# A change to a kernel

A Trainium2 kernel in Tile for eight cores. Each change is traced through the code before it is run; then its result is given, and at the end why.

## The inputs

From the reference program:

~~~python
D_MODEL = 1024
BATCH = 1
SEQ = 512
DEPTH = 2
D_MIX = D_MODEL
D_A = D_MIX // 2
D_B = D_MIX - D_A
G_A = 8
DG_A = D_A // G_A
H_B = 8
DH_B = D_B // H_B
CHUNK = 128
Q_BLOCK = 128
PROJ_COLS = 2 * D_A + 3 * D_B
PEER_HEADS = 8
PEER_DK = 128
PEER_HALF = PEER_DK // 2
N_KEYS = 128
N_EXPERTS = N_KEYS * N_KEYS
PEER_TOPK = 16
PEER_TOK_BLOCK = 128
EPS = 1e-6
kernel_name = "hybrid_gmlp_stickbreak_peer_adaln"
_drawn_inputs = setup_float32
def setup_float32(seed: int = 0) -> dict:
    key = jax.random.key(0)
    ks = jax.random.split(key, 20)
    f = jnp.float32
    L = DEPTH
    x = jax.random.normal(ks[0], (BATCH, SEQ, D_MODEL), f)
    c = jax.random.normal(ks[1], (BATCH, D_MODEL), f)
    ada_w = jax.random.normal(ks[2], (L, D_MODEL, 6 * D_MODEL), f) * (0.5 * D_MODEL ** -0.5)
    ada_b = jax.random.normal(ks[3], (L, 6 * D_MODEL), f) * 0.02
    norm1_g = 1.0 + 0.02 * jax.random.normal(ks[4], (L, D_MODEL), f)
    norm2_g = 1.0 + 0.02 * jax.random.normal(ks[5], (L, D_MODEL), f)
    w_in = jax.random.normal(ks[6], (L, D_MODEL, PROJ_COLS), f) * D_MODEL ** -0.5
    sgu_w = jax.random.normal(ks[7], (L, G_A, CHUNK, CHUNK), f) * CHUNK ** -0.5
    sgu_b = 1.0 + 0.02 * jax.random.normal(ks[8], (L, G_A, CHUNK), f)
    out_norm_a = 1.0 + 0.02 * jax.random.normal(ks[9], (L, D_A), f)
    out_norm_b = 1.0 + 0.02 * jax.random.normal(ks[10], (L, D_B), f)
    w_out = jax.random.normal(ks[11], (L, D_MIX, D_MODEL), f) * D_MIX ** -0.5
    peer_wq = jax.random.normal(ks[12], (L, D_MODEL, PEER_HEADS * PEER_DK), f) * D_MODEL ** -0.5
    peer_k1 = jax.random.normal(ks[13], (L, N_KEYS, PEER_HALF), f) * PEER_HALF ** -0.5
    peer_k2 = jax.random.normal(ks[14], (L, N_KEYS, PEER_HALF), f) * PEER_HALF ** -0.5
    peer_u = jax.random.normal(ks[15], (L, N_EXPERTS, D_MODEL), f) * D_MODEL ** -0.5
    peer_v = jax.random.normal(ks[16], (L, N_EXPERTS, D_MODEL), f) * PEER_HEADS ** -0.5
    final_g = 1.0 + 0.02 * jax.random.normal(ks[17], (D_MODEL,), f)
    return {"x": x, "c": c, "ada_w": ada_w, "ada_b": ada_b, "norm1_g": norm1_g,
            "norm2_g": norm2_g, "w_in": w_in, "sgu_w": sgu_w, "sgu_b": sgu_b,
            "out_norm_a": out_norm_a, "out_norm_b": out_norm_b, "w_out": w_out,
            "peer_wq": peer_wq, "peer_k1": peer_k1, "peer_k2": peer_k2,
            "peer_u": peer_u, "peer_v": peer_v, "final_g": final_g}
def setup_float32(seed=0):
    import zlib
    import numpy as np
    out = dict(_drawn_inputs(seed))
    spreads = {}
    factors = {'norm1_g': 4.634,
     'norm2_g': 4.761,
     'sgu_b': 8.0,
     'out_norm_a': 6.804,
     'out_norm_b': 6.781,
     'final_g': 2.866}
    for name, (base, spread) in spreads.items():
        noise = np.random.default_rng([zlib.crc32(name.encode()), seed]).standard_normal(out[name].shape)
        drawn = base * np.exp(spread * noise) if base else spread * noise
        out[name] = __import__('jax').numpy.asarray(drawn.astype(out[name].dtype))
    for name, factor in factors.items():
        out[name] = (out[name] * factor).astype(out[name].dtype)
    return out
def setup_inputs():
    return {k: jnp.asarray(v).astype(jnp.bfloat16) for k, v in setup_float32(0).items()}
~~~

## The kernel

This version passes the check below.

~~~python
from concourse import bass, mybir
from concourse.kernels.custom_comms import mesh
F32 = mybir.dt.float32
BF = mybir.dt.bfloat16
HF = mybir.dt.float16
U32 = mybir.dt.uint32
AF = mybir.ActivationFunctionType
ALU = mybir.AluOpType
AX = mybir.AxisListType
CORES = ("core_a", "core_b", "hbm")
GROUPS = [list(range(8))]
EPS = 1e-6
NEG = -3.0e38
RECTS = ((0, 1, 16), (1, 1, 8), (2, 2, 5), (4, 4, 3), (8, 8, 1))
NC = sum(a * b for _, a, b in RECTS)
def input_shard_spec():
    return {
        "c": (None, CORES),
        "ada_w": (None, CORES, None),
        "sgu_w": (None, CORES, None, None),
        "sgu_b": (None, CORES, None),
        "out_norm_a": (None, CORES),
        "out_norm_b": (None, CORES),
        "peer_u": (None, CORES, None),
        "peer_v": (None, CORES, None),
    }
def kernel(tc, ins, outs):
    from contextlib import ExitStack
    with ExitStack() as es:
        _Kernel(tc, ins, outs, es).run()
class _Kernel:
    def __init__(self, tc, ins, outs, es):
        self.tc, self.nc, self.out = tc, tc.nc, outs[0]
        self.i = {k: v for k, v in ins.items()}
        self.sb = es.enter_context(tc.sbuf_pool(name="sb", bufs=1))
        self.ps = es.enter_context(tc.psum_pool(name="ps", bufs=1))
    def t(self, shape, dt, tag, bufs=1):
        return self.sb.tile(shape, dt, name=tag, tag=tag, bufs=bufs)
    def p(self, tag, dt=F32, shape=(128, 512)):
        n = {"m": 3, "u": 2, "v": 2, "g": 1}[tag]
        return self.ps.tile(list(shape), dt, name="ps_" + tag, tag=tag, bufs=n)
    def consts(self):
        nc = self.nc
        g = nc.gpsimd
        def sel(ap, pattern, base, cm, op, fill):
            g.affine_select(out=ap, in_=ap, pattern=pattern, base=base, channel_multiplier=cm, compare_op=op, fill=fill)
        self.ident = self.t([128, 128], BF, "ident")
        nc.vector.memset(self.ident[:], 1.0)
        sel(self.ident[:], [[-1, 128]], 0, 1, ALU.is_equal, 0.0)
        self.ones = self.t([128, 128], BF, "ones")
        nc.vector.memset(self.ones[:], 1.0)
        self.onesn = self.t([128, 128], BF, "onesn")
        nc.vector.memset(self.onesn[:], -1.0)
        self.trin = self.t([128, 128], BF, "trin")
        nc.vector.memset(self.trin[:], -1.0)
        sel(self.trin[:], [[-1, 128]], 0, 1, ALU.is_gt, 0.0)
        self.iota2 = self.t([128, 128, 2], BF, "iota2")
        g.iota(self.iota2[:], pattern=[[1, 128], [0, 2]], base=0, channel_multiplier=0, allow_small_or_imprecise_dtypes=True)
        self.iotac = self.t([128, NC], F32, "iotac")
        g.iota(self.iotac[:], pattern=[[1, NC]], base=0, channel_multiplier=0, allow_small_or_imprecise_dtypes=True)
        self.maskh = self.t([128, 4], BF, "maskh")
        nc.vector.memset(self.maskh[:], 1.0)
        sel(self.maskh[:], [[-32, 4]], 0, 1, ALU.is_ge, 0.0)
        sel(self.maskh[:], [[32, 4]], 31, -1, ALU.is_ge, 0.0)
        self.r32 = self.t([128, 32], BF, "r32")
        nc.vector.memset(self.r32[:], 0.0)
        for h in range(4):
            sel(self.r32[:], [[-1, 32]], -32 * h, 1, ALU.not_equal, 1.0)
        self.eps = self.t([128, 1], F32, "eps")
        nc.vector.memset(self.eps[:], EPS)
    def load_params(self):
        nc, i = self.nc, self.i
        p1 = self.t([45, 128], BF, "p1")
        d = nc.sync.dma_start
        d(out=p1[44:45, :], in_=i["c"][:, :])
        d(out=p1[0:16, :], in_=i["norm1_g"][:, :].rearrange("l (k p) -> (l k) p", p=128))
        d(out=p1[16:32, :], in_=i["norm2_g"][:, :].rearrange("l (k p) -> (l k) p", p=128))
        d(out=p1[32:40, :], in_=i["final_g"][:].rearrange("(k p) -> k p", p=128))
        d(out=p1[40:42, 0:64], in_=i["out_norm_a"][:, :])
        d(out=p1[40:42, 64:128], in_=i["out_norm_b"][:, :])
        d(out=p1[42:44, :], in_=i["sgu_b"][:, 0, :])
        p2 = self.t([96, 128], BF, "p2")
        d(out=p2[:], in_=i["ada_b"][:, :].rearrange("l (k p) -> (l k) p", p=128))
        ps = self.p("m", BF, (128, 1024))
        nc.tensor.transpose(ps[:, 0:45], p1[:], self.ident[0:45, 0:45])
        nc.tensor.transpose(ps[:, 64:160], p2[:], self.ident[0:96, 0:96])
        self.par = self.t([128, 45], F32, "par")
        self.adab = self.t([128, 96], F32, "adab")
        nc.vector.tensor_copy(self.par[:], ps[:, 0:45])
        nc.vector.tensor_copy(self.adab[:], ps[:, 64:160])
        c = self.par[:, 44:45]
        e = self.t([128, 1], F32, "ce")
        nc.scalar.activation(e[:], c, AF.Exp, scale=-1.0)
        nc.vector.tensor_scalar(e[:], e[:], 1.0, None, ALU.add)
        nc.vector.reciprocal(e[:], e[:])
        self.cact = self.t([128, 1], HF, "cact")
        nc.vector.tensor_tensor(self.cact[:], e[:], c, ALU.mult)
    def load_x(self):
        nc = self.nc
        pid = nc.sync.partition_id()
        self.xT = []
        for b in range(2):
            xo = self.t([32, 1024], BF, "xo", 1)
            nc.sync.dma_start(out=xo[:], in_=self.i["x"][0, bass.ds(pid * 32 + 256 * b, 32), :])
            ps = self.p("m", BF, (128, 1024))
            for k in range(8):
                nc.tensor.transpose(ps[:, 32 * k:32 * k + 32], xo[:, 128 * k:128 * k + 128], self.ident[0:32, 0:32])
            xT = self.t([128, 8, 32], F32, "xT", 4)
            nc.vector.tensor_copy(xT[:].rearrange("p k t -> p (k t)"), ps[:, 0:256])
            self.xT.append(xT)
    def load_ada(self, l):
        nc = self.nc
        parts = []
        for q in range(4):
            a = self.t([128, 1536], BF, "w4", 4)
            nc.sync.dma_start(out=a[:], in_=self.i["ada_w"][l, :, 1536 * q:1536 * q + 1536])
            parts.append(a)
        return parts
    def mods(self, l, halves):
        nc = self.nc
        ps = self.p("m")
        for n in range(48):
            a = halves[n // 12]
            o = (n % 12) * 128
            nc.tensor.matmul(ps[:, n:n + 1], lhsT=a[:, o:o + 128], rhs=self.cact[:], start=True, stop=True)
        mp = self.t([128, 48], F32, "modp", 2)
        nc.vector.tensor_copy(mp[:], ps[:, 0:48])
        ma = self.t([128, 8, 48], F32, "moda", 1)
        mesh.tile_mesh_allgather_device(self.tc, ma[:], mp[:], "R p f -> S p R f", replica_groups=GROUPS)
        m = self.t([128, 6, 8], F32, f"mod{l}")
        mf = m[:].rearrange("p j k -> p (j k)")
        nc.vector.tensor_reduce(mf, ma[:].rearrange("p r c -> p c r"), AX.X, ALU.add)
        nc.vector.tensor_tensor(mf, mf, self.adab[:, 48 * l:48 * l + 48], ALU.add)
        a1 = self.t([128, 8], F32, f"a1_{l}")
        a2 = self.t([128, 8], F32, f"a2_{l}")
        nc.vector.scalar_tensor_tensor(a1[:], m[:, 1, :], 1.0, self.par[:, 8 * l:8 * l + 8], ALU.add, ALU.mult)
        nc.vector.scalar_tensor_tensor(a2[:], m[:, 4, :], 1.0, self.par[:, 16 + 8 * l:24 + 8 * l], ALU.add, ALU.mult)
        self.mod[l], self.a1[l], self.a2[l] = m, a1, a2
    def load_win(self, l):
        nc = self.nc
        pid = nc.sync.partition_id()
        w = self.t([128, 8, 5, 64], BF, "win", 1)
        src = self.i["w_in"][l, :, :].rearrange("(k p) (f r c) -> p k f (r c)", p=128, f=5, c=64)
        for slot, f in enumerate((0, 1, 4, 2, 3)):
            nc.sync.dma_start(out=w[:, :, slot, :], in_=src[:, :, f, bass.ds(pid * 64, 64)])
        self.win[l] = w
    def load_small(self):
        nc = self.nc
        self.wc, self.kk = [], []
        for l in range(2):
            s = self.t([128, 128], BF, "sguw", 2)
            nc.sync.dma_start(out=s[:], in_=self.i["sgu_w"][l, 0, :, :])
            nc.gpsimd.affine_select(out=s[:], in_=s[:], pattern=[[-1, 128]], base=0, channel_multiplier=1, compare_op=ALU.is_ge, fill=0.0)
            k = self.t([128, 128], BF, "knat", 2)
            nc.sync.dma_start(out=k[:, 0:64], in_=self.i["peer_k1"][l, :, :])
            nc.sync.dma_start(out=k[:, 64:128], in_=self.i["peer_k2"][l, :, :])
            ps = self.p("m", BF, (128, 1024))
            nc.tensor.transpose(ps[:, 0:128], s[:], self.ident[:])
            nc.tensor.transpose(ps[:, 128:256], k[:], self.ident[:])
            w = self.t([128, 128], BF, f"wc{l}")
            kt = self.t([128, 128], BF, f"kk{l}")
            nc.vector.tensor_copy(w[:], ps[:, 0:128])
            nc.vector.tensor_copy(kt[:], ps[:, 128:256])
            self.wc.append(w)
            self.kk.append(kt)
    def load_sq(self, name, l):
        nc = self.nc
        w = self.t([128, 8, 1024], BF, name, 1)
        s = self.i[name][l, :, :]
        for q in range(8):
            if name == "w_out":
                nc.sync.dma_start(out=w[0:64, q, :], in_=s[64 * q:64 * q + 64, :])
                nc.sync.dma_start(out=w[64:128, q, :], in_=s[512 + 64 * q:576 + 64 * q, :])
            else:
                nc.sync.dma_start(out=w[:, q, :], in_=s[128 * q:128 * q + 128, :])
        return w
    def load_u(self, l):
        nc = self.nc
        self.UT[l] = []
        for e in range(16):
            un = self.t([128, 1024], BF, "unat", 2)
            nc.sync.dma_start(out=un[:], in_=self.i["peer_u"][l, 128 * e:128 * e + 128, :])
            ps = self.p("m", BF, (128, 1024))
            for k in range(8):
                nc.tensor.transpose(ps[:, 128 * k:128 * k + 128], un[:, 128 * k:128 * k + 128], self.ident[:])
            ut = self.t([128, 8, 128], BF, "UT", 16)
            if e % 2 == 0:
                nc.vector.tensor_copy(ut[:].rearrange("p k e -> p (k e)"), ps[:])
            else:
                nc.scalar.copy(ut[:].rearrange("p k e -> p (k e)"), ps[:])
            self.UT[l].append(ut)
    def load_v(self, l):
        nc = self.nc
        self.V[l] = []
        for e in range(16):
            v = self.t([128, 1024], BF, "V", 16)
            nc.sync.dma_start(out=v[:], in_=self.i["peer_v"][l, 128 * e:128 * e + 128, :])
            self.V[l].append(v)
    def rstd(self, out, in_, n):
        nc = self.nc
        pp, s = in_.start_partition(), in_.shape[0]
        nc.scalar.activation(out, in_, AF.Ln, bias=self.eps[pp:pp + s, :], scale=1.0 / n)
        nc.scalar.activation(out, out, AF.Exp, scale=-0.5)
    def norm(self, xT, a, sh, out):
        nc = self.nc
        sq = self.t([128, 256], BF, "nsq", 1)
        nc.scalar.square(sq[:], xT[:].rearrange("p k t -> p (k t)"))
        ps = self.p("m")
        for k in range(8):
            nc.tensor.matmul(ps[:, 0:32], lhsT=self.ones[:], rhs=sq[:, 32 * k:32 * k + 32], start=k == 0, stop=k == 7)
        r = self.t([128, 32], F32, "nr", 2)
        self.rstd(r[:], ps[:, 0:32], 1024.0)
        tmp = self.t([128, 8, 32], F32, "ntmp", 2)
        nc.vector.tensor_tensor(tmp[:], xT[:], r[:].unsqueeze(1).to_broadcast([128, 8, 32]), ALU.mult)
        ab = a.unsqueeze(2).to_broadcast([128, 8, 32])
        if sh is None:
            nc.vector.tensor_tensor(out, tmp[:], ab, ALU.mult)
            return
        nc.vector.tensor_tensor(tmp[:], tmp[:], ab, ALU.mult)
        nc.vector.tensor_tensor(out, tmp[:], sh.unsqueeze(2).to_broadcast([128, 8, 32]), ALU.add)
    def gather(self, hT, tag):
        H = self.t([128, 8, 8, 32], HF, "H", 3)
        mesh.tile_mesh_allgather_device(self.tc, H[:], hT[:], "R p k t -> S p k R t", replica_groups=GROUPS)
        return H
    def pre(self, l, b):
        hT = self.t([128, 8, 32], HF, "hT", 2)
        self.norm(self.xT[b], self.a1[l][:], self.mod[l][:, 0, :], hT[:])
        self.H[b] = self.gather(hT, "H")
    def mix(self, l, b):
        nc = self.nc
        H, win = self.H[b], self.win[l]
        if b == 0:
            self.kT = self.t([64, 512], HF, "kT", 2)
            self.vb = []
        ps = self.p("m")
        for k in range(8):
            nc.tensor.matmul(ps[:, 0:256], lhsT=win[:, k, 3:5, :], rhs=H[:, k, :, :], start=k == 0, stop=k == 7)
        qT = self.t([64, 256], HF, "qT", 2)
        nc.scalar.mul(qT[:], ps[0:64, 0:256], 0.125)
        nc.vector.tensor_copy(self.kT[:, 256 * b:256 * b + 256], ps[64:128, 0:256])
        pt = self.p("m")
        for tt in range(2):
            for k in range(8):
                nc.tensor.matmul(pt[:, 192 * tt:192 * tt + 192], lhsT=H[:, k, 4 * tt:4 * tt + 4, :], rhs=win[:, k, 0:3, :],
                                 start=k == 0, stop=k == 7)
        ptv = pt[:, 0:384].rearrange("p (t c) -> p t c", t=2)
        vb = self.t([128, 2, 64], HF, "vb", 4)
        nc.vector.tensor_copy(vb[:], ptv[:, :, 128:192])
        self.vb += [vb[:, 0, :], vb[:, 1, :]]
        uv = self.t([128, 2, 128], F32, "uv", 1)
        nc.scalar.activation(uv[:], ptv[:, :, 0:128], AF.Gelu_apprx_tanh)
        ymix = self.t([128, 256], HF, "ymix", 2)
        ptab, ltab = [], []
        for jp in range(b + 1):
            diag = jp == b
            w = 384 if diag else 512
            zp = self.p("m")
            for j in (0, 1):
                t0 = 128 if diag and j else 0
                nc.tensor.matmul(zp[:, 256 * j:256 * j + 256 - t0], lhsT=self.kT[:, 256 * jp + 128 * j:256 * jp + 128 * j + 128],
                                 rhs=qT[:, t0:256], start=True, stop=True)
            ab = self.t([128, 512], F32, "att_a", 1)
            nc.scalar.activation(ab[:, 0:w], zp[:, 0:w], AF.Abs)
            nc.scalar.activation(ab[:, 0:w], ab[:, 0:w], AF.Exp, scale=-1.0)
            nc.scalar.activation(ab[:, 0:w], ab[:, 0:w], AF.Ln, bias=1.0)
            sp = self.t([128, 512], BF, "att_sp", 2)
            nc.vector.scalar_tensor_tensor(sp[:, 0:w], zp[:, 0:w], 0.0, ab[:, 0:w], ALU.max, ALU.add)
            ls = self.t([128, 512], BF, "att_ls", 2)
            nc.vector.scalar_tensor_tensor(ls[:, 0:w], zp[:, 0:w], 0.0, ab[:, 0:w], ALU.min, ALU.subtract)
            if diag:
                self.causal(sp, 0.0)
                self.causal(ls, -1.0e30)
            ptab.append(sp)
            ltab.append(ls)
        aT = []
        for jp in range(b + 1):
            diag = jp == b
            w = 384 if diag else 512
            pp = self.p("m")
            for j in (0, 1):
                t0 = 128 if diag and j else 0
                o = pp[:, 256 * j:256 * j + 256 - t0]
                terms = [(self.trin, ptab[jp][:, 256 * j:256 * j + 256 - t0], t0)]
                for j2 in range(2 * jp + j + 1, 2 * b + 2):
                    u0 = 128 if j2 == 2 * b + 1 else 0
                    c0 = 256 * (j2 % 2)
                    terms.append((self.onesn, ptab[j2 // 2][:, c0:c0 + 256 - u0], u0))
                nc.tensor.matmul(o, lhsT=self.ident[:], rhs=ltab[jp][:, 256 * j:256 * j + 256 - t0], start=True, stop=False)
                for n, (wt, rh, u0) in enumerate(terms):
                    nc.tensor.matmul(pp[:, 256 * j + u0 - t0:256 * j + 256 - t0], lhsT=wt[:], rhs=rh, start=False,
                                     stop=n == len(terms) - 1)
            a = self.t([128, 512], HF, "att_p", 2)
            nc.scalar.activation(a[:, 0:w], pp[:, 0:w], AF.Exp)
            aT.append(a)
        yp = self.p("m")
        for j in range(2 * b + 2):
            t0 = 128 if j == 2 * b + 1 else 0
            c0 = 256 * (j % 2)
            nc.tensor.matmul(yp[64:128, t0:256], lhsT=self.vb[j], rhs=aT[j // 2][:, c0:c0 + 256 - t0],
                             start=j == 0, stop=j == 2 * b + 1)
        sq = self.t([128, 256], BF, "ysq", 1)
        nc.scalar.square(sq[64:128, :], yp[64:128, 0:256])
        sp2 = self.p("m")
        nc.tensor.matmul(sp2[64:128, 0:256], lhsT=self.ones[64:128, 0:64], rhs=sq[64:128, :], start=True, stop=True)
        ry = self.t([128, 256], F32, "ry", 1)
        self.rstd(ry[64:128, :], sp2[64:128, 0:256], 64.0)
        nc.vector.scalar_tensor_tensor(ymix[64:128, :], yp[64:128, 0:256], self.par[64:128, 40 + l:41 + l], ry[64:128, :],
                                       ALU.mult, ALU.mult)
        st = self.t([128, 2, 6], F32, "bnst", 2)
        mv = self.t([128, 2, 2], F32, "bnmv", 2)
        for tt in range(2):
            nc.vector.bn_stats(st[:, tt, :], uv[:, tt, 64:128])
            nc.vector.bn_aggr(mv[:, tt, :], st[:, tt, :])
        rv = self.t([128, 2], F32, "rv", 2)
        self.rstd(rv[:], mv[:, :, 1], 1.0)
        vn = self.t([128, 2, 64], BF, "vn", 2)
        for tt in range(2):
            nc.vector.tensor_scalar(vn[:, tt, :], uv[:, tt, 64:128], mv[:, tt, 0:1], rv[:, tt:tt + 1], ALU.subtract, ALU.mult)
        sg = self.p("m")
        nc.tensor.matmul(sg[:, 0:128], lhsT=self.wc[l][:], rhs=vn[:].rearrange("p t c -> p (t c)"), start=True, stop=True)
        ya = self.t([128, 2, 64], F32, "ya", 1)
        nc.vector.scalar_tensor_tensor(ya[:], sg[:, 0:128].rearrange("p (t c) -> p t c", t=2), self.par[:, 42 + l:43 + l],
                                       uv[:, :, 0:64], ALU.add, ALU.mult)
        ysq = self.t([128, 2, 64], F32, "yasq", 1)
        nc.vector.tensor_tensor(ysq[:], ya[:], ya[:], ALU.mult)
        ss = self.t([128, 2], F32, "yass", 2)
        nc.vector.tensor_reduce(ss[:], ysq[:], AX.X, ALU.add)
        ra = self.t([128, 2], F32, "ra", 2)
        self.rstd(ra[:], ss[:], 64.0)
        yn = self.t([128, 2, 64], BF, "yn", 2)
        nc.vector.tensor_tensor(yn[:], ya[:], ra[:].unsqueeze(2).to_broadcast([128, 2, 64]), ALU.mult)
        tp = self.p("m", BF, (128, 1024))
        for tt in range(2):
            nc.tensor.transpose(tp[0:64, 128 * tt:128 * tt + 128], yn[:, tt, :], self.ident[:])
        nc.vector.tensor_scalar(ymix[0:64, :], tp[0:64, 0:256], self.par[0:64, 40 + l:41 + l], None, ALU.mult)
        Y = self.t([128, 8, 32], HF, "Y", 2)
        mesh.tile_mesh_alltoall_device(self.tc, Y[:], ymix[:].rearrange("p (r t) -> p r t", r=8), "R p S f -> S p R f",
                                       replica_groups=GROUPS)
        self.Y[b] = Y
    def causal(self, tl, fill):
        for c0 in (0, 256):
            self.nc.gpsimd.affine_select(out=tl[:, c0:c0 + 128], in_=tl[:, c0:c0 + 128], pattern=[[1, 128]], base=0,
                                         channel_multiplier=-1, compare_op=ALU.is_gt, fill=fill)
    def post(self, l, b):
        nc = self.nc
        Y = self.Y[b]
        ps = self.p("m")
        for k in range(8):
            for r in range(8):
                nc.tensor.matmul(ps[:, 32 * k:32 * k + 32], lhsT=self.wout[:, r, 128 * k:128 * k + 128], rhs=Y[:, r, :],
                                 start=r == 0, stop=r == 7)
        self.residual(b, ps, self.mod[l][:, 2, :])
        hT = self.t([128, 8, 32], HF, "h2T", 2)
        self.norm(self.xT[b], self.a2[l][:], self.mod[l][:, 3, :], hT[:])
        self.h2T[b] = hT
        self.H2[b] = self.gather(hT, "H2")
    def residual(self, b, ps, gate):
        nc = self.nc
        tmp = self.t([128, 8, 32], F32, "ntmp", 2)
        nc.vector.tensor_tensor(tmp[:], ps[:, 0:256].rearrange("p (k t) -> p k t", k=8),
                                gate.unsqueeze(2).to_broadcast([128, 8, 32]), ALU.mult)
        x2 = self.t([128, 8, 32], F32, "xT", 4)
        nc.vector.tensor_tensor(x2[:], tmp[:], self.xT[b][:], ALU.add)
        self.xT[b] = x2
    def router(self, l, b):
        nc = self.nc
        v = nc.vector
        hT = self.h2T[b]
        ps = self.p("m")
        for h in range(8):
            for k in range(8):
                nc.tensor.matmul(ps[:, 32 * h:32 * h + 32], lhsT=self.wq[:, k, 128 * h:128 * h + 128], rhs=hT[:, k, :],
                                 start=k == 0, stop=k == 7)
        qT = self.t([128, 256], HF, "rq", 1)
        nc.scalar.copy(qT[:], ps[:, 0:256])
        S = []
        for w in range(2):
            sp = self.p("m")
            for h in range(8):
                hp, g = h % 4, h // 4
                nc.tensor.matmul(sp[32 * hp:32 * hp + 32, 128 * g:128 * g + 128], lhsT=qT[64 * w:64 * w + 64, 32 * h:32 * h + 32],
                                 rhs=self.kk[l][64 * w:64 * w + 64, :], start=True, stop=True, tile_position=(64 * w, 32 * hp))
            s = self.t([128, 2, 128], F32, "rs", 2)
            nc.scalar.copy(s[:].rearrange("p g n -> p (g n)"), sp[:, 0:256])
            S.append(s)
        vals = self.t([128, 2, 2, 16], F32, "rv16", 2)
        idx = self.t([128, 2, 2, 16], U32, "ri16", 2)
        for g in range(2):
            for w in range(2):
                self.top16(vals[:, w, g, :], idx[:, w, g, :], S[w][:, g, :], 128)
        idf = self.t([128, 2, 2, 16], F32, "rif", 2)
        v.tensor_copy(idf[:], idx[:])
        v.tensor_scalar(idf[:, 0], idf[:, 0], 128.0, None, ALU.mult)
        cand = self.t([128, 2, NC], F32, "cand", 1)
        cidx = self.t([128, 2, NC], F32, "cidx", 1)
        off = 0
        for j, n1, n2 in RECTS:
            for dst, src in ((cand, vals), (cidx, idf)):
                v.tensor_tensor(dst[:, :, off:off + n1 * n2].rearrange("p g (a b) -> p g a b", a=n1),
                                src[:, 0, :, j:j + n1].unsqueeze(3).to_broadcast([128, 2, n1, n2]),
                                src[:, 1, :, 0:n2].unsqueeze(2).to_broadcast([128, 2, n1, n2]), ALU.add)
            off += n1 * n2
        top = self.t([128, 2, 16], F32, "ctop", 2)
        pos = self.t([128, 2, 16], U32, "cpos", 2)
        for g in range(2):
            self.top16(top[:, g, :], pos[:, g, :], cand[:, g, :], NC)
        posf = self.t([128, 2, 16], F32, "cposf", 2)
        v.tensor_copy(posf[:], pos[:])
        ci = self.t([128, 2, 16], F32, "ci", 2)
        for g in range(2):
            eq = self.t([128, 16, NC], F32, "w4", 4)
            v.tensor_tensor(eq[:], posf[:, g, :].unsqueeze(2).to_broadcast([128, 16, NC]),
                            self.iotac[:].unsqueeze(1).to_broadcast([128, 16, NC]), ALU.is_equal)
            v.tensor_tensor(eq[:], eq[:], cidx[:, g, :].unsqueeze(1).to_broadcast([128, 16, NC]), ALU.mult)
            v.tensor_reduce(ci[:, g, :], eq[:], AX.X, ALU.add)
        ciu = self.t([128, 2, 16], U32, "ciu", 2)
        v.tensor_copy(ciu[:], ci[:])
        i12 = self.t([128, 2, 2, 16], U32, "i12", 2)
        v.tensor_single_scalar(i12[:, 0], ciu[:], 7, ALU.logical_shift_right)
        v.tensor_single_scalar(i12[:, 1], ciu[:], 127, ALU.bitwise_and)
        qgk = self.t([128, 3, 2, 16], BF, "qgk", 2)
        v.tensor_copy(qgk[:, 1:3], i12[:])
        ex = self.t([128, 2, 16], F32, "ex", 2)
        v.tensor_tensor(ex[:], top[:], top[:, :, 0:1].to_broadcast([128, 2, 16]), ALU.subtract)
        nc.scalar.activation(ex[:], ex[:], AF.Exp)
        es = self.t([128, 2], F32, "es", 2)
        v.tensor_reduce(es[:], ex[:], AX.X, ALU.add)
        v.reciprocal(es[:], es[:])
        v.tensor_tensor(qgk[:, 0], ex[:], es[:].unsqueeze(2).to_broadcast([128, 2, 16]), ALU.mult)
        E = self.t([128, 6, 4, 16], BF, "E", 1)
        v.tensor_tensor(E[:], qgk[:].rearrange("p q g k -> p (q g) k").unsqueeze(2).to_broadcast([128, 6, 4, 16]),
                        self.maskh[:].unsqueeze(1).unsqueeze(3).to_broadcast([128, 6, 4, 16]), ALU.mult)
        tp = self.p("m")
        for q in range(3):
            for g in range(2):
                nc.tensor.matmul(tp[64 * g:64 * g + 64, 32 * q:32 * q + 32], lhsT=E[:, 2 * q + g, :, :], rhs=self.r32[:],
                                 start=True, stop=True, tile_position=(0, 64 * g))
        hk = self.t([128, 3, 32], BF, "hk", 2)
        v.tensor_copy(hk[:].rearrange("p q t -> p (q t)"), tp[:, 0:96])
        sh = [128, 8, 128, 2]
        Gs = self.t([128, 128, 32], BF, "Gs", 1)
        for th in range(2):
            hv = hk[:, :, 16 * th:16 * th + 16].rearrange("p q (a b) -> p q a b", b=2)
            oh = []
            for q in (1, 2):
                o = self.t(sh, BF, "w4", 4)
                v.tensor_tensor(o[:], self.iota2[:].unsqueeze(1).to_broadcast(sh), hv[:, q].unsqueeze(2).to_broadcast(sh),
                                ALU.is_equal)
                oh.append(o)
            v.tensor_tensor(oh[0][:], oh[0][:], hv[:, 0].unsqueeze(2).to_broadcast(sh), ALU.mult)
            for tq in range(4):
                pg = self.p("g")
                for n in range(4):
                    tk = 4 * tq + n
                    nc.tensor.matmul(pg[:, 128 * n:128 * n + 128], lhsT=oh[1][:, tk // 2, :, tk % 2],
                                     rhs=oh[0][:, tk // 2, :, tk % 2], start=True, stop=True)
                t0 = 16 * th + 4 * tq
                dst = Gs[:, :, t0:t0 + 4].rearrange("p i t -> p t i")
                src = pg[:].rearrange("p (t i) -> p t i", t=4)
                if tq % 2:
                    v.tensor_copy(dst, src)
                else:
                    nc.scalar.copy(dst, src)
        Gr = self.t([128, 16, 8, 32], BF, "Gr", 1)
        gs = Gs[:].rearrange("p (r i) t -> p r i t", r=8)
        for q in range(2):
            mesh.tile_mesh_alltoall_device(self.tc, Gr[:, 8 * q:8 * q + 8], gs[:, :, 8 * q:8 * q + 8, :], "R p S i t -> S p i R t",
                                           replica_groups=GROUPS)
        self.Gr[b] = Gr
    def top16(self, vals, idx, src, n):
        v = self.nc.vector
        tmp = self.t([128, 128], F32, "t16", 2)
        v.max(vals[:, 0:8], src)
        v.max_index(idx[:, 0:8], vals[:, 0:8], src)
        v.match_replace(tmp[:, 0:n], vals[:, 0:8], src, NEG)
        v.max(vals[:, 8:16], tmp[:, 0:n])
        v.max_index(idx[:, 8:16], vals[:, 8:16], tmp[:, 0:n])
    def up(self, l, b):
        nc = self.nc
        H2 = self.H2[b]
        A = [self.t([128, 4, 256], BF, "A", 4) for _ in range(4)]
        for ep in range(8):
            ps = self.p("u")
            for s in range(2):
                for k in range(8):
                    nc.tensor.matmul(ps[:, 256 * s:256 * s + 256], lhsT=self.UT[l][2 * ep + s][:, k, :], rhs=H2[:, k, :, :],
                                     start=k == 0, stop=k == 7)
            nc.scalar.activation(A[ep // 2][:, 2 * (ep % 2):2 * (ep % 2) + 2, :].rearrange("p e t -> p (e t)"), ps[:],
                                 AF.Gelu_apprx_tanh)
        self.A[b] = A
    def down(self, l, b):
        nc = self.nc
        A, Gr = self.A[b], self.Gr[b]
        for q in range(4):
            nc.vector.tensor_tensor(A[q][:], A[q][:], Gr[:, 4 * q:4 * q + 4, :, :].rearrange("p i r t -> p i (r t)"), ALU.mult)
        ys = self.t([128, 8, 256], BF, "w4", 4)
        for kp in range(4):
            ps = self.p("v")
            for s in range(2):
                k = 2 * kp + s
                for e in range(16):
                    nc.tensor.matmul(ps[:, 256 * s:256 * s + 256], lhsT=self.V[l][e][:, 128 * k:128 * k + 128],
                                     rhs=A[e // 4][:, e % 4, :], start=e == 0, stop=e == 15)
            dst = ys[:, 2 * kp:2 * kp + 2, :].rearrange("p k t -> p (k t)")
            src = ps[:]
            if kp % 2:
                nc.vector.tensor_copy(dst, src)
            else:
                nc.scalar.copy(dst, src)
        yr = self.t([128, 8, 8, 32], BF, "yr", 1)
        mesh.tile_mesh_alltoall_device(self.tc, yr[:], ys[:].rearrange("p k (r t) -> p k r t", r=8), "R p k S t -> S p R k t",
                                       replica_groups=GROUPS)
        ps = self.p("m")
        for r in range(8):
            nc.tensor.matmul(ps[:, 0:256], lhsT=self.ident[:], rhs=yr[:, r, :, :], start=r == 0, stop=r == 7)
        self.residual(b, ps, self.mod[l][:, 5, :])
    def fin(self, b):
        nc = self.nc
        y = self.t([128, 8, 32], BF, "hT", 2)
        self.norm(self.xT[b], self.par[:, 32:40], None, y[:])
        ps = self.p("m", BF, (128, 1024))
        for k in range(8):
            nc.tensor.transpose(ps[0:32, 128 * k:128 * k + 128], y[:, k, :], self.ident[:])
        yo = self.t([32, 1024], BF, "xo", 1)
        nc.vector.tensor_copy(yo[:], ps[0:32, :])
        ya = self.t([32, 8, 1024], BF, ("peer_wq", "w_out")[b], 1)
        mesh.tile_mesh_allgather_device(self.tc, ya[:], yo[:], "R p f -> S p R f", replica_groups=GROUPS)
        nc.sync.dma_start(out=self.out[0, 256 * b:256 * b + 256, :].rearrange("(r p) d -> p r d", p=32), in_=ya[:])
    def run(self):
        self.mod, self.a1, self.a2 = {}, {}, {}
        self.win, self.UT, self.V = {}, {}, {}
        self.H, self.H2, self.h2T, self.Y, self.Gr, self.A = {}, {}, {}, {}, {}, {}
        self.consts()
        self.load_params()
        ada = self.load_ada(0)
        self.load_x()
        self.mods(0, ada)
        self.load_win(0)
        self.load_small()
        self.pre(0, 0)
        self.pre(0, 1)
        self.mods(1, self.load_ada(1))
        self.wout = self.load_sq("w_out", 0)
        self.mix(0, 0)
        self.load_u(0)
        self.wq = self.load_sq("peer_wq", 0)
        self.post(0, 0)
        self.load_v(0)
        self.router(0, 0)
        self.mix(0, 1)
        self.post(0, 1)
        self.up(0, 0)
        self.router(0, 1)
        self.load_win(1)
        self.wout = self.load_sq("w_out", 1)
        self.wq = self.load_sq("peer_wq", 1)
        self.down(0, 0)
        self.pre(1, 0)
        self.mix(1, 0)
        self.post(1, 0)
        self.up(0, 1)
        self.load_u(1)
        self.router(1, 0)
        self.down(0, 1)
        self.load_v(1)
        self.pre(1, 1)
        self.mix(1, 1)
        self.post(1, 1)
        self.up(1, 0)
        self.router(1, 1)
        self.down(1, 0)
        self.fin(0)
        self.up(1, 1)
        self.down(1, 1)
        self.fin(1)
~~~

## The check

Each version is built for the chip and then run in the instruction-level simulator with its race detector on. The run must end, and the outputs must be finite and agree with the reference within bounds. A version can fail by a data race, a semaphore race, a deadlock, NaN or inf, wrong values, a read of memory that it has not written, or a refusal by the build. The simulator fills memory that was never written with NaN and refuses most reads of bytes that still belong to an earlier tile. Tile gives a tile its slot at its first write; tiles of one tag take their slots in the order in which the code first writes them, while other ready work may be reordered; a deadlock over slots is found when the kernel is built.

## Change 1, to the kernel above

~~~diff
--- before.py
+++ after.py
@@ -10,9 +10,8 @@
 CORES = ("core_a", "core_b", "hbm")
 GROUPS = [list(range(8))]
 EPS = 1e-6
+LNEXP = "natural_log_exp_and_others"
 NEG = -3.0e38
-RECTS = ((0, 1, 16), (1, 1, 8), (2, 2, 5), (4, 4, 3), (8, 8, 1))
-NC = sum(a * b for _, a, b in RECTS)
 def input_shard_spec():
     return {
         "c": (None, CORES),
@@ -56,8 +55,10 @@
         sel(self.trin[:], [[-1, 128]], 0, 1, ALU.is_gt, 0.0)
         self.iota2 = self.t([128, 128, 2], BF, "iota2")
         g.iota(self.iota2[:], pattern=[[1, 128], [0, 2]], base=0, channel_multiplier=0, allow_small_or_imprecise_dtypes=True)
-        self.iotac = self.t([128, NC], F32, "iotac")
-        g.iota(self.iotac[:], pattern=[[1, NC]], base=0, channel_multiplier=0, allow_small_or_imprecise_dtypes=True)
+        self.iotac = self.t([128, 16], BF, "iotac")
+        g.iota(self.iotac[:], pattern=[[1, 16]], base=0, channel_multiplier=0, allow_small_or_imprecise_dtypes=True)
+        self.cand = self.t([128, 2, 7, 16], F32, "cand")
+        nc.vector.memset(self.cand[:], NEG)
         self.maskh = self.t([128, 4], BF, "maskh")
         nc.vector.memset(self.maskh[:], 1.0)
         sel(self.maskh[:], [[-32, 4]], 0, 1, ALU.is_ge, 0.0)
@@ -97,10 +98,10 @@
         nc.vector.tensor_tensor(self.cact[:], e[:], c, ALU.mult)
     def load_x(self):
         nc = self.nc
-        pid = nc.sync.partition_id()
+        pid = self.pid
         self.xT = []
         for b in range(2):
-            xo = self.t([32, 1024], BF, "xo", 1)
+            xo = self.t([32, 1024], BF, "A", 1)
             nc.sync.dma_start(out=xo[:], in_=self.i["x"][0, bass.ds(pid * 32 + 256 * b, 32), :])
             ps = self.p("m", BF, (128, 1024))
             for k in range(8):
@@ -125,7 +126,7 @@
             nc.tensor.matmul(ps[:, n:n + 1], lhsT=a[:, o:o + 128], rhs=self.cact[:], start=True, stop=True)
         mp = self.t([128, 48], F32, "modp", 2)
         nc.vector.tensor_copy(mp[:], ps[:, 0:48])
-        ma = self.t([128, 8, 48], F32, "moda", 1)
+        ma = self.t([128, 8, 48], F32, "w4", 4)
         mesh.tile_mesh_allgather_device(self.tc, ma[:], mp[:], "R p f -> S p R f", replica_groups=GROUPS)
         m = self.t([128, 6, 8], F32, f"mod{l}")
         mf = m[:].rearrange("p j k -> p (j k)")
@@ -138,7 +139,7 @@
         self.mod[l], self.a1[l], self.a2[l] = m, a1, a2
     def load_win(self, l):
         nc = self.nc
-        pid = nc.sync.partition_id()
+        pid = self.pid
         w = self.t([128, 8, 5, 64], BF, "win", 1)
         src = self.i["w_in"][l, :, :].rearrange("(k p) (f r c) -> p k f (r c)", p=128, f=5, c=64)
         for slot, f in enumerate((0, 1, 4, 2, 3)):
@@ -178,16 +179,17 @@
         nc = self.nc
         self.UT[l] = []
         for e in range(16):
-            un = self.t([128, 1024], BF, "unat", 2)
+            un = self.t([128, 1024], BF, "unat", 3)
             nc.sync.dma_start(out=un[:], in_=self.i["peer_u"][l, 128 * e:128 * e + 128, :])
             ps = self.p("m", BF, (128, 1024))
             for k in range(8):
                 nc.tensor.transpose(ps[:, 128 * k:128 * k + 128], un[:, 128 * k:128 * k + 128], self.ident[:])
             ut = self.t([128, 8, 128], BF, "UT", 16)
-            if e % 2 == 0:
-                nc.vector.tensor_copy(ut[:].rearrange("p k e -> p (k e)"), ps[:])
+            dst = ut[:].rearrange("p k e -> p (k e)")
+            if e % 2:
+                nc.vector.tensor_copy(dst, ps[:])
             else:
-                nc.scalar.copy(ut[:].rearrange("p k e -> p (k e)"), ps[:])
+                nc.scalar.copy(dst, ps[:])
             self.UT[l].append(ut)
     def load_v(self, l):
         nc = self.nc
@@ -248,7 +250,7 @@
         nc.vector.tensor_copy(vb[:], ptv[:, :, 128:192])
         self.vb += [vb[:, 0, :], vb[:, 1, :]]
         uv = self.t([128, 2, 128], F32, "uv", 1)
-        nc.scalar.activation(uv[:], ptv[:, :, 0:128], AF.Gelu_apprx_tanh)
+        self.gelu_exp(uv[:], ptv[:, :, 0:128])
         ymix = self.t([128, 256], HF, "ymix", 2)
         ptab, ltab = [], []
         for jp in range(b + 1):
@@ -337,6 +339,16 @@
         mesh.tile_mesh_alltoall_device(self.tc, Y[:], ymix[:].rearrange("p (r t) -> p r t", r=8), "R p S f -> S p R f",
                                        replica_groups=GROUPS)
         self.Y[b] = Y
+    def gelu_exp(self, out, z):
+        nc = self.nc
+        a = self.t([128, 2, 128], F32, "ge_a", 1)
+        nc.scalar.activation(a[:], z, AF.Square, scale=0.044715 ** 0.5)
+        nc.vector.scalar_tensor_tensor(a[:], a[:], 1.0, z, ALU.add, ALU.mult)
+        nc.vector.tensor_scalar(a[:], a[:], -50.0, None, ALU.max)
+        nc.scalar.activation(a[:], a[:], AF.Exp, scale=-1.5957691216057308)
+        nc.vector.tensor_scalar(a[:], a[:], 1.0, None, ALU.add)
+        nc.vector.reciprocal(a[:], a[:])
+        nc.vector.tensor_tensor(out, z, a[:], ALU.mult)
     def causal(self, tl, fill):
         for c0 in (0, 256):
             self.nc.gpsimd.affine_select(out=tl[:, c0:c0 + 128], in_=tl[:, c0:c0 + 128], pattern=[[1, 128]], base=0,
@@ -388,38 +400,35 @@
         for g in range(2):
             for w in range(2):
                 self.top16(vals[:, w, g, :], idx[:, w, g, :], S[w][:, g, :], 128)
-        idf = self.t([128, 2, 2, 16], F32, "rif", 2)
+        idf = self.t([128, 2, 2, 16], BF, "rif", 2)
         v.tensor_copy(idf[:], idx[:])
-        v.tensor_scalar(idf[:, 0], idf[:, 0], 128.0, None, ALU.mult)
-        cand = self.t([128, 2, NC], F32, "cand", 1)
-        cidx = self.t([128, 2, NC], F32, "cidx", 1)
-        off = 0
-        for j, n1, n2 in RECTS:
-            for dst, src in ((cand, vals), (cidx, idf)):
-                v.tensor_tensor(dst[:, :, off:off + n1 * n2].rearrange("p g (a b) -> p g a b", a=n1),
-                                src[:, 0, :, j:j + n1].unsqueeze(3).to_broadcast([128, 2, n1, n2]),
-                                src[:, 1, :, 0:n2].unsqueeze(2).to_broadcast([128, 2, n1, n2]), ALU.add)
-            off += n1 * n2
+        cand = self.cand
+        v.tensor_tensor(cand[:, :, 0:4, :], vals[:, 0, :, 0:4].unsqueeze(3).to_broadcast([128, 2, 4, 16]),
+                        vals[:, 1].unsqueeze(2).to_broadcast([128, 2, 4, 16]), ALU.add)
+        v.tensor_tensor(cand[:, :, 4:7, 4:16], vals[:, 0, :, 4:16].unsqueeze(2).to_broadcast([128, 2, 3, 12]),
+                        vals[:, 1, :, 0:3].unsqueeze(3).to_broadcast([128, 2, 3, 12]), ALU.add)
         top = self.t([128, 2, 16], F32, "ctop", 2)
         pos = self.t([128, 2, 16], U32, "cpos", 2)
         for g in range(2):
-            self.top16(top[:, g, :], pos[:, g, :], cand[:, g, :], NC)
-        posf = self.t([128, 2, 16], F32, "cposf", 2)
-        v.tensor_copy(posf[:], pos[:])
-        ci = self.t([128, 2, 16], F32, "ci", 2)
-        for g in range(2):
-            eq = self.t([128, 16, NC], F32, "w4", 4)
-            v.tensor_tensor(eq[:], posf[:, g, :].unsqueeze(2).to_broadcast([128, 16, NC]),
-                            self.iotac[:].unsqueeze(1).to_broadcast([128, 16, NC]), ALU.is_equal)
-            v.tensor_tensor(eq[:], eq[:], cidx[:, g, :].unsqueeze(1).to_broadcast([128, 16, NC]), ALU.mult)
-            v.tensor_reduce(ci[:, g, :], eq[:], AX.X, ALU.add)
-        ciu = self.t([128, 2, 16], U32, "ciu", 2)
-        v.tensor_copy(ciu[:], ci[:])
-        i12 = self.t([128, 2, 2, 16], U32, "i12", 2)
-        v.tensor_single_scalar(i12[:, 0], ciu[:], 7, ALU.logical_shift_right)
-        v.tensor_single_scalar(i12[:, 1], ciu[:], 127, ALU.bitwise_and)
+            self.top16(top[:, g, :], pos[:, g, :], cand[:, g, :, :].rearrange("p a b -> p (a b)"), 112)
+        ab = self.t([128, 4, 2, 16], U32, "pab", 1)
+        v.tensor_scalar(ab[:, 0], pos[:], 4, 3, ALU.logical_shift_right, ALU.bitwise_and)
+        v.tensor_single_scalar(ab[:, 1], pos[:], 15, ALU.bitwise_and)
+        v.tensor_single_scalar(ab[:, 2], pos[:], 6, ALU.logical_shift_right)
+        v.tensor_tensor(ab[:, 3], ab[:, 0], ab[:, 1], ALU.bitwise_xor)
+        v.tensor_tensor(ab[:, 3], ab[:, 3], ab[:, 2], ALU.mult)
+        v.tensor_tensor(ab[:, 0:2], ab[:, 0:2], ab[:, 3].unsqueeze(1).to_broadcast([128, 2, 2, 16]), ALU.bitwise_xor)
+        jj = self.t([128, 2, 32], BF, "pjj", 1)
+        v.tensor_copy(jj[:], ab[:, 0:2].rearrange("p w g k -> p w (g k)"))
         qgk = self.t([128, 3, 2, 16], BF, "qgk", 2)
-        v.tensor_copy(qgk[:, 1:3], i12[:])
+        for w in range(2):
+            eq = self.t([128, 2, 16, 16], BF, "peq", 1)
+            ef = eq[:].rearrange("p g k j -> p (g k) j")
+            v.tensor_tensor(ef, self.iotac[:].unsqueeze(1).to_broadcast([128, 32, 16]),
+                            jj[:, w].unsqueeze(2).to_broadcast([128, 32, 16]), ALU.is_equal)
+            v.tensor_tensor(eq[:], eq[:], idf[:, w].unsqueeze(2).to_broadcast([128, 2, 16, 16]), ALU.mult)
+            with nc.allow_low_precision("one nonzero term, an integer below 128"):
+                v.tensor_reduce(qgk[:, 1 + w].rearrange("p g k -> p (g k)"), ef, AX.X, ALU.add)
         ex = self.t([128, 2, 16], F32, "ex", 2)
         v.tensor_tensor(ex[:], top[:], top[:, :, 0:1].to_broadcast([128, 2, 16]), ALU.subtract)
         nc.scalar.activation(ex[:], ex[:], AF.Exp)
@@ -447,7 +456,10 @@
                 v.tensor_tensor(o[:], self.iota2[:].unsqueeze(1).to_broadcast(sh), hv[:, q].unsqueeze(2).to_broadcast(sh),
                                 ALU.is_equal)
                 oh.append(o)
-            v.tensor_tensor(oh[0][:], oh[0][:], hv[:, 0].unsqueeze(2).to_broadcast(sh), ALU.mult)
+            for z in range(4):
+                e = v if th == 0 else nc.gpsimd
+                e.tensor_tensor(oh[0][:, 2 * z:2 * z + 2], oh[0][:, 2 * z:2 * z + 2],
+                                hv[:, 0, 2 * z:2 * z + 2].unsqueeze(2).to_broadcast([128, 2, 128, 2]), ALU.mult)
             for tq in range(4):
                 pg = self.p("g")
                 for n in range(4):
@@ -457,7 +469,7 @@
                 t0 = 16 * th + 4 * tq
                 dst = Gs[:, :, t0:t0 + 4].rearrange("p i t -> p t i")
                 src = pg[:].rearrange("p (t i) -> p t i", t=4)
-                if tq % 2:
+                if tq == 1:
                     v.tensor_copy(dst, src)
                 else:
                     nc.scalar.copy(dst, src)
@@ -478,21 +490,28 @@
     def up(self, l, b):
         nc = self.nc
         H2 = self.H2[b]
-        A = [self.t([128, 4, 256], BF, "A", 4) for _ in range(4)]
+        A = self.t([128, 16, 256], BF, "A", 1)
         for ep in range(8):
             ps = self.p("u")
             for s in range(2):
                 for k in range(8):
                     nc.tensor.matmul(ps[:, 256 * s:256 * s + 256], lhsT=self.UT[l][2 * ep + s][:, k, :], rhs=H2[:, k, :, :],
                                      start=k == 0, stop=k == 7)
-            nc.scalar.activation(A[ep // 2][:, 2 * (ep % 2):2 * (ep % 2) + 2, :].rearrange("p e t -> p (e t)"), ps[:],
-                                 AF.Gelu_apprx_tanh)
+            dst = A[:, 2 * ep:2 * ep + 2, :].rearrange("p e t -> p (e t)")
+            if ep % 2:
+                nc.vector.tensor_copy(dst, ps[:])
+            else:
+                nc.scalar.copy(dst, ps[:])
+        last = nc.scalar.activation(A[:], A[:], AF.Gelu_apprx_tanh)
+        with self.tc.issue_after(last.ins):
+            nc.scalar.preload_act_table_set(LNEXP)
         self.A[b] = A
     def down(self, l, b):
         nc = self.nc
         A, Gr = self.A[b], self.Gr[b]
         for q in range(4):
-            nc.vector.tensor_tensor(A[q][:], A[q][:], Gr[:, 4 * q:4 * q + 4, :, :].rearrange("p i r t -> p i (r t)"), ALU.mult)
+            a4 = A[:, 4 * q:4 * q + 4, :]
+            nc.vector.tensor_tensor(a4, a4, Gr[:, 4 * q:4 * q + 4, :, :].rearrange("p i r t -> p i (r t)"), ALU.mult)
         ys = self.t([128, 8, 256], BF, "w4", 4)
         for kp in range(4):
             ps = self.p("v")
@@ -500,7 +519,7 @@
                 k = 2 * kp + s
                 for e in range(16):
                     nc.tensor.matmul(ps[:, 256 * s:256 * s + 256], lhsT=self.V[l][e][:, 128 * k:128 * k + 128],
-                                     rhs=A[e // 4][:, e % 4, :], start=e == 0, stop=e == 15)
+                                     rhs=A[:, e, :], start=e == 0, stop=e == 15)
             dst = ys[:, 2 * kp:2 * kp + 2, :].rearrange("p k t -> p (k t)")
             src = ps[:]
             if kp % 2:
@@ -521,12 +540,14 @@
         ps = self.p("m", BF, (128, 1024))
         for k in range(8):
             nc.tensor.transpose(ps[0:32, 128 * k:128 * k + 128], y[:, k, :], self.ident[:])
-        yo = self.t([32, 1024], BF, "xo", 1)
+        yo = self.t([32, 1024], BF, "A", 1)
         nc.vector.tensor_copy(yo[:], ps[0:32, :])
         ya = self.t([32, 8, 1024], BF, ("peer_wq", "w_out")[b], 1)
         mesh.tile_mesh_allgather_device(self.tc, ya[:], yo[:], "R p f -> S p R f", replica_groups=GROUPS)
         nc.sync.dma_start(out=self.out[0, 256 * b:256 * b + 256, :].rearrange("(r p) d -> p r d", p=32), in_=ya[:])
     def run(self):
+        self.pid = self.nc.sync.partition_id()
+        self.nc.scalar.preload_act_table_set(LNEXP)
         self.mod, self.a1, self.a2 = {}, {}, {}
         self.win, self.UT, self.V = {}, {}, {}
         self.H, self.H2, self.h2T, self.Y, self.Gr, self.A = {}, {}, {}, {}, {}, {}
@@ -537,37 +558,37 @@
         self.mods(0, ada)
         self.load_win(0)
         self.load_small()
+        self.wout = self.load_sq("w_out", 0)
+        self.wq = self.load_sq("peer_wq", 0)
         self.pre(0, 0)
         self.pre(0, 1)
-        self.mods(1, self.load_ada(1))
-        self.wout = self.load_sq("w_out", 0)
         self.mix(0, 0)
-        self.load_u(0)
-        self.wq = self.load_sq("peer_wq", 0)
         self.post(0, 0)
-        self.load_v(0)
         self.router(0, 0)
         self.mix(0, 1)
         self.post(0, 1)
+        self.load_u(0)
+        self.load_v(0)
+        self.mods(1, self.load_ada(1))
+        self.load_win(1)
         self.up(0, 0)
         self.router(0, 1)
-        self.load_win(1)
         self.wout = self.load_sq("w_out", 1)
         self.wq = self.load_sq("peer_wq", 1)
         self.down(0, 0)
         self.pre(1, 0)
         self.mix(1, 0)
         self.post(1, 0)
+        self.router(1, 0)
         self.up(0, 1)
         self.load_u(1)
-        self.router(1, 0)
         self.down(0, 1)
         self.load_v(1)
         self.pre(1, 1)
         self.mix(1, 1)
         self.post(1, 1)
+        self.router(1, 1)
         self.up(1, 0)
-        self.router(1, 1)
         self.down(1, 0)
         self.fin(0)
         self.up(1, 1)
~~~

### Trace

1. Hunks in order.
 - Constants: `LNEXP` added; `RECTS` and `NC` removed.
 - `consts`: `iotac` becomes 16 bf16 columns; a persistent `self.cand` [128, 2, 7, 16] is filled with `NEG`.
 - `load_x`: shared `self.pid`; `xo` moves to tag "A", one buffer.
 - `mods`: `ma` moves to tag "w4".
 - `load_win`: shared `self.pid`.
 - `load_u`: "unat" goes from 2 to 3 buffers; copy engines swap.
 - `mix`: `gelu_exp` replaces the table Gelu, with new tag "ge_a".
 - `router`: new candidate layout, integer decoding, "pab", "pjj", "peq"; four multiplies per `th`, on GpSimd for `th == 1`; copy split `tq == 1`.
 - `up`: one A tile, raw copies, one in-place Gelu, a table preload.
 - `down`: indices follow. `fin`: `yo` moves to tag "A".
 - `run`: `pid` and preload at the head; loads, `mods(1)` and routers move.

2. Names. Is `NC` or `RECTS` still read? The `iotac` width, `cand`, `cidx`, `eq` and the `top16` argument were their uses, and all are replaced; `top16` takes `n`. `self.pid` is set on the first line of `run`, before `load_x` and `load_win`. No loop rewrites it, and the code is unrolled. Closed.

3. Tag "A", one slot. First writes run xo(0), xo(1), A(0,0), A(0,1), A(1,0), yo(0), A(1,1), yo(1). The readers are: xo by the transposes before the next `xo`; A(0,0) by `down(0,0)`, before `up(0,1)`; A(0,1) by `down(0,1)`, before `up(1,0)`; A(1,0) by `down(1,0)`, before `fin(0)`; yo(0) by its gather, before `up(1,1)`. Each owner's last reader precedes the next writer in code. Sizes 2048 and 8192 bytes share one 8192-byte slot. No cycle.

4. Tag "w4", four slots. In `mods(0)` four ada tiles fill the slots and `ma` is the fifth. Can it get one? It is written after `mp`, which follows all 48 matmuls, so the ada tiles have been read. For l = 1 the ada tiles follow the four `o` tiles of `router(0,0)`, which the pg matmuls release; `ma` is then reduced into `mf`, and `router(0,1)` follows. As a remote destination on a recycled tag, `ma` is like `ya` on "w_out", also a recycled slot. Closed.

5. Tag "Gr", one slot, and moved routers. `router(1,0)` now precedes `up(0,1)`. Its exchange needs Gr(0,1) released by `down(0,1)`, which comes later in code. Does `down(0,1)` depend on that exchange? Up to its own exchange, it needs A(0,1) (slot freed by `down(0,0)`), H2 from `post(0,1)`, UT, V and a w4 slot. The w4 tiles of `router(1,0)` need Gs(1,0), which waits for the exchange of Gs(0,1), which needs only `down(0,0)`. The chain ends. `router(1,1)` likewise needs `down(1,0)`; its Gs waits for the exchange of Gs(1,0), freed by `down(0,1)`; A(1,0) waits for `down(0,1)` as well. No cycle.

6. Other tags. "H", three slots: fills are H(0,0), H(0,1), H2(0,0), H2(0,1), H(1,0), H2(1,0), H(1,1), H2(1,1). The fourth has a slot once `mix(0,0)` is done, the fifth once `mix(0,1)` is, the sixth once `up(0,0)` is, the seventh once `mix(1,0)` or `up(0,1)` is, the eighth once both are; all precede. `load_win(1)` follows `mix(0,1)`. UT and V of layer 1 follow `up(0,1)` and `down(0,1)`. The second "w_out" and "peer_wq" loads follow `post(0,1)` and `router(0,1)`. `fin` reuses them after `post(1,1)` and `router(1,1)`. `mod[1]` is set before `pre(1,0)`.

7. Space. Added: unat 2048, ge_a 1024, cand 896, pab 512, pjj 128, peq 1024, total 5632 bytes. Freed: xo 2048, moda 1536, old cand and cidx 864, rif 256, cposf, ci and ciu 768, i12 512, iotac 184, total 6168. No growth.

8. Candidates. Needed pairs satisfy (i+1)(j+1) ≤ 16. Rows 0..3 hold i = row with every j. For i ≥ 4, j ≤ 2: row 4+m holds `vals0[c] + vals1[m]` at columns c = 4..15. All pairs are covered, none twice. Are columns 0..3 of rows 4..6 unwritten? The memset gives them `NEG` and no router overwrites them. Broadcast shapes are [128,2,4,16] and [128,2,3,12] on both sides. 112 values fit `tmp` of 128.

9. Decoding. pos = 16·row + col. Position 37: ab0 = 2, ab1 = 5, ab2 = 0, so no swap: i = 2, j = 5. Position 89 (row 5, col 9): ab0 = 1, ab1 = 9, ab2 = 1, xor 8; ab0 = 9, ab1 = 1, as i = 9, j = 1. Last, 111: ab0 = 2, ab1 = 15, swapped to 15 and 2. The Trainium skill's page on DVE scalar operands says bitwise operations are exact on the 32-bit lane; the small multiply is below 2^24. `jj` ≤ 15 and `idf` ≤ 127 are exact in bf16. One term survives each reduction, and the output is wrapped in `allow_low_precision`. `qgk[:, 1]` receives first-key indices and `qgk[:, 2]` second-key ones, the order the one-hot code reads.

10. GpSimd multiply. `oh[0]` and `hk` are SBUF tiles; the pieces 2z..2z+1 for z = 0..3 cover all 8 pairs, shape [128,2,128,2]. The Trainium skill's PSUM page forbids GpSimd PSUM operands; none occurs here. Vector writes `oh[0]`, GpSimd multiplies, TensorE reads: all tracked tile accesses.

11. `gelu_exp`. a = 0.044715z², then (a+1)z, clamped at −50; the exponent is at most about 79.8, e^79.8 ≈ 4.5e34, finite, and its reciprocal is finite. A large positive argument gives exp 0 and output z. 2·sqrt(2/π) = 1.59577 matches the tanh form. Each Vector instruction has at most one PSUM input, `z`, as the PSUM page requires.

12. `up`. ep = 0 writes rows 0..1, ep = 3 rows 6..7, ep = 7 rows 14..15; all 16 are written before the in-place Gelu over 4096 elements. Element-by-element overwriting is aligned. The extra bf16 rounding before Gelu is about 0.4 % at most per element, random, comparable with the existing bf16 A. `issue_after` puts the preload behind the Gelu on ScalarE; the skill's ScalarE page says a missing function gives wrong data but that a compiler pass places a load before each activation that needs one.

13. Weighing. No slot cycle, unwritten read, illegal operand or index fault was found. Riskiest are the swapped coordinates of rows 4..6, closed by the two xor lines, and the one-slot Gr behind the moved routers, closed by the independence of the multiplies in `down(0,1)`, which release Gr(0,1), from the exchange that waits for the slot. What remains is unseen builder behaviour of the preload and precision calls. The forecast is a pass.

Verdict before the run: it passes the check (chance of passing: 80 in 100).

### Result

The version passed the check.

## Why change 1 passed

A near version deadlocked:

~~~text
concourse.bass_interp.DeadlockException: Deadlock detected!
Tile w4_170 (needed by I-171, InstDMACopy from kernel.py::105) is waiting for a slot of tag 'w4' (without tag= or offset=, a tile's tag is its name) of pool 'sb' (bufs=4); all of that tag's slots are held by w4_162, w4_164, w4_166, w4_168.
Tile unat_1102 (needed by I-1103, InstDMACopy from kernel.py::183) is waiting for a slot of tag 'unat' (without tag= or offset=, a tile's tag is its name) of pool 'sb' (bufs=3); all of that tag's slots are held by unat_1063, unat_1076, unat_1089.
[cut]
~~~

From that version to this one:

~~~diff
--- before.py
+++ after.py
@@ -102,5 +102,5 @@
         self.xT = []
         for b in range(2):
-            xo = self.t([32, 1024], BF, "w4", 4)
+            xo = self.t([32, 1024], BF, "A", 1)
             nc.sync.dma_start(out=xo[:], in_=self.i["x"][0, bass.ds(pid * 32 + 256 * b, 32), :])
             ps = self.p("m", BF, (128, 1024))
@@ -348,5 +348,6 @@
         nc.scalar.activation(a[:], a[:], AF.Exp, scale=-1.5957691216057308)
         nc.vector.tensor_scalar(a[:], a[:], 1.0, None, ALU.add)
-        nc.vector.tensor_tensor(out, z, a[:], ALU.divide)
+        nc.vector.reciprocal(a[:], a[:])
+        nc.vector.tensor_tensor(out, z, a[:], ALU.mult)
     def causal(self, tl, fill):
         for c0 in (0, 256):
@@ -540,5 +541,5 @@
         for k in range(8):
             nc.tensor.transpose(ps[0:32, 128 * k:128 * k + 128], y[:, k, :], self.ident[:])
-        yo = self.t([32, 1024], BF, "w4", 4)
+        yo = self.t([32, 1024], BF, "A", 1)
         nc.vector.tensor_copy(yo[:], ps[0:32, :])
         ya = self.t([32, 8, 1024], BF, ("peer_wq", "w_out")[b], 1)
~~~

The place most likely to break is `load_x`, which runs between `load_ada(0)` and `mods(0, ada)`. `load_ada(0)` fills all four "w4" slots, and only the 48 matmuls in `mods(0, ada)` release them.

In the near version `xo` was `"w4", 4`. The message shows the result: w4_170, written by a DMA copy, waits while w4_162, w4_164, w4_166 and w4_168 hold every slot. Its line 105 is the `dma_start` into `xo` in the diff's numbering, and the four holders are the only earlier "w4" tiles, the ada tiles; `xo` is the fifth.

Those matmuls could not run first because of the "m" tag. The `ps` of `load_x` is first written by transposes of `xo`, and the `ps` of `mods` comes later in code under the same tag. By the check's text, tiles of one tag are first written in code order. So `xo` waits for the ada slots, their readers wait for the `ps` of `mods`, and that waits for `xo`.

unat_1102, the fourth "unat" tile of `load_u(0)`, is likely stuck behind the same "m" order.

Here `xo = self.t([32, 1024], BF, "A", 1)` takes a slot that is empty at that point. The second `xo` needs only the first one's transposes. The diff's other two changes, the division in `gelu_exp` and the tag of `yo`, come later in code than the waiting `xo`, and the printed message names neither. The earlier kernel was protected by its own tag "xo". `ma`, still in "w4", is safe because `mp` follows all 48 matmuls.

The trace in hindsight. The forecast was right. Step 3, which follows tag "A" from `xo` to `yo`, clears the line that matters, and step 4 counts the four ada tiles and shows why `ma` gets a slot. Neither asks what `xo` would do beside those tiles, nor checks the code order of "m" across `load_x` and `mods`; step 13 ranks the xor decoding and "Gr" as riskiest instead.

Step 4's closing of `ma` as a remote destination rested on likeness to `ya`. The run settles the doubts about the preload and the precision wrapper for the checker only; behaviour on a chip is not run.

To carry over. When a change moves a tile to a shared tag, list which tiles hold its slots at that point in code, and check that their releasing readers do not need a tile of another tag (here PSUM "m") that is first written after the moved tile's own reader.
